# A change to a kernel

A Trainium2 kernel in raw Bass. Each change is traced through the code before it is run; then its result is given, and at the end why.

## The inputs

From the reference program:

~~~python
D_MODEL = 1024
BATCH = 1
SEQ = 512
DEPTH = 1
DEC_BATCH = 8
DEC_SEQ = 16
PAST_LEN = 128
CHUNK = 64
N_HEADS = 8
HEAD_DIM = 64
V_DIM = 2 * HEAD_DIM
QK_WIDTH = N_HEADS * 2 * HEAD_DIM
ATTN_WIDTH = N_HEADS * V_DIM
ATTN_SCALE = HEAD_DIM ** -0.5
Q_BLOCK = 128
C_CONV = D_MODEL
CONV_K = 31
SPLITS = [QK_WIDTH, 2 * QK_WIDTH, 2 * QK_WIDTH + ATTN_WIDTH, 2 * QK_WIDTH + ATTN_WIDTH + 2 * C_CONV]
W_IN_COLS = SPLITS[-1] + 2 * D_MODEL
PEER_HEADS = 8
N_KEYS = 128
N_EXPERTS = N_KEYS * N_KEYS
PEER_TOPK = 16
D_KEY = 256
D_KEY_HALF = D_KEY // 2
PEER_BLOCK = 128
EPS = 1e-6
NEG_INF = -1e30
kernel_name = "chunk_causal_diffattn_conformer_peer"
_drawn_inputs = setup_inputs
def setup_inputs(seed: int = 0) -> dict:
    key = jax.random.key(seed)
    ks = jax.random.split(key, 32)
    f32 = jnp.float32
    def nrm(k, shape, scale):
        return jax.random.normal(k, shape, f32) * scale
    L = DEPTH
    return {
        "x_prompt": nrm(ks[0], (BATCH, SEQ, D_MODEL), 1.0),
        "x_sample": nrm(ks[1], (DEC_BATCH, DEC_SEQ, D_MODEL), 1.0),
        "cache_k": nrm(ks[2], (L, DEC_BATCH, PAST_LEN, N_HEADS, 2, HEAD_DIM), 1.0),
        "cache_v": nrm(ks[3], (L, DEC_BATCH, PAST_LEN, N_HEADS, V_DIM), 1.0),
        "cache_conv": nrm(ks[4], (L, DEC_BATCH, CONV_K - 1, C_CONV), 1.0),
        "g_mix": 1.0 + nrm(ks[5], (L, D_MODEL), 0.02),
        "w_in": nrm(ks[6], (L, D_MODEL, W_IN_COLS), D_MODEL ** -0.5),
        "b_gate": nrm(ks[7], (L, 2 * D_MODEL), 0.01),
        "g_qn": 1.0 + nrm(ks[8], (L, HEAD_DIM), 0.02),
        "g_kn": 1.0 + nrm(ks[9], (L, HEAD_DIM), 0.02),
        "lam_q1": nrm(ks[10], (L, HEAD_DIM), 0.1),
        "lam_k1": nrm(ks[11], (L, HEAD_DIM), 0.1),
        "lam_q2": nrm(ks[12], (L, HEAD_DIM), 0.1),
        "lam_k2": nrm(ks[13], (L, HEAD_DIM), 0.1),
        "g_sub": 1.0 + nrm(ks[14], (L, V_DIM), 0.02),
        "w_attn_out": nrm(ks[15], (L, ATTN_WIDTH, D_MODEL), ATTN_WIDTH ** -0.5),
        "w_dw": nrm(ks[16], (L, CONV_K, 1, C_CONV), CONV_K ** -0.5),
        "b_dw": nrm(ks[17], (L, C_CONV), 0.01),
        "g_cln": 1.0 + nrm(ks[18], (L, C_CONV), 0.02),
        "b_cln": nrm(ks[19], (L, C_CONV), 0.01),
        "w_conv_out": nrm(ks[20], (L, C_CONV, D_MODEL), C_CONV ** -0.5),
        "w_out": nrm(ks[21], (L, D_MODEL, D_MODEL), D_MODEL ** -0.5),
        "g_ffn": 1.0 + nrm(ks[22], (L, D_MODEL), 0.02),
        "w_pq": nrm(ks[23], (L, D_MODEL, PEER_HEADS * D_KEY), D_MODEL ** -0.5),
        "sub_keys": nrm(ks[24], (L, PEER_HEADS, 2, N_KEYS, D_KEY_HALF), D_KEY_HALF ** -0.5),
        "expert_u": nrm(ks[25], (L, N_EXPERTS, D_MODEL), D_MODEL ** -0.5),
        "expert_v": nrm(ks[26], (L, N_EXPERTS, D_MODEL), PEER_HEADS ** -0.5),
    }
def setup_inputs(seed=0):
    import zlib
    import numpy as np
    out = dict(_drawn_inputs(seed))
    spreads = {}
    factors = {'b_gate': 6.527,
     'g_qn': 3.113,
     'lam_q1': 132.067,
     'g_sub': 37.352,
     'b_dw': 3.855,
     'g_cln': 43.871,
     'b_cln': 83.431,
     'lam_q2': 28.728,
     'g_ffn': 16.35,
     'lam_k2': 8.0}
    for name, (base, spread) in spreads.items():
        noise = np.random.default_rng([zlib.crc32(name.encode()), seed]).standard_normal(out[name].shape)
        drawn = base * np.exp(spread * noise) if base else spread * noise
        out[name] = __import__('jax').numpy.asarray(drawn.astype(out[name].dtype))
    for name, factor in factors.items():
        out[name] = (out[name] * factor).astype(out[name].dtype)
    return out
~~~

## The kernel

This version passes the check below. Parts that the changes do not touch are left out, as marked.

~~~python
import math
from contextlib import ExitStack
import concourse.bass as bass
from concourse import mybir
ALU = mybir.AluOpType
ACT = mybir.ActivationFunctionType
AX_X = mybir.AxisListType.X
F32 = mybir.dt.float32
U32 = mybir.dt.uint32
P = 128
D = 1024
DT = D // P
PROMPT = 512
TOK = 640
TILES = TOK // P
# ... lines 16 to 21 left out
TAPS = 31
HIST = TAPS - 1
# ... lines 24 to 27 left out
PH = 8
TOPK = 16
NKEYS = 128
T_OF = (256, 256, STREAMS * NEW)
# ... lines 32 to 40 left out
W_RING = 3
# ... lines 42 to 45 left out
GATHERS = TILES * PH * TOPK
PER_TILE = PH * TOPK
IDX_RING = 4
ROUTES = TILES * PH
C_GMIX, C_BGATE, C_BDW, C_GCLN, C_BCLN, C_GSUB, C_GQ, C_M, C_NM, C_EPS = 0, 8, 24, 32, 40, 48, 49, 51, 52, 53
C_I32, C_DW = 54, 86
COLS = C_DW + DT * TAPS
R_LAM, R_IOTA, R_GFFN = 0, 4 * DH, 4 * DH + TOPK
ROWS = R_GFFN
# ... lines 55 to 73 left out
class Chain:
    def __init__(self, eng, sem):
        self.eng, self.sem, self.n = eng, sem, 0
    def did(self, instruction):
        self.n += 1
        instruction.then_inc(self.sem, 1)
    def settled(self):
        self.eng.wait_ge(self.sem, self.n)
    def restart(self):
        self.settled()
        self.eng.sem_clear(self.sem)
# ... lines 85 to 91 left out
class Weave:
# ... lines 93 to 96 left out
    def go_on(self):
        pieces = 0
        while True:
            if self.route < self.scored and pieces < 2 and self.i >= TOPK * (self.route - 2) + 3 * self.piece - 3:
                self.search(self.route, self.piece)
                self.piece += 1
                pieces += 1
                if self.piece == PIECES:
                    self.route, self.piece = self.route + 1, 0
            elif self.i < min(int(self.due), TOPK * self.route):
                if self.i == PER_TILE * (self.held + 1):
                    self.held += 1
                    self.due = self.i - HOLD
# ... lines 110 to 116 left out
        self.go_on()
        self.due = min(self.due, self.i + 4.0)
    def close(self):
        while self.i < GATHERS:
# ... lines 121 to 127 stand in the diff
COST_ONORM = (1.5, 1.5, 1)
PIECES = 6
ATTEND_STEPS = (19, 19, 19)
class Front:
# ... lines 132 to 139 left out
def walk(do, gather, search, mark=None):
    weave = Weave(gather, search)
    pay = weave.pay
# ... lines 143 to 146 left out
    for g in range(GROUPS):
# ... lines 148 to 153 left out
        for s in range(12):
# ... lines 155 to 160 left out
            elif s < 9:
                do("qk_out", g, s - 1)
            else:
                do("values_out", g, s - 9)
# ... lines 165 to 170 stand in the diff
        do("values_out", g, 3)
        for s in range(ATTEND_STEPS[g]):
            if s < 2 * DT:
                do("diags", g, s // 2, s % 2)
# ... lines 175 to 179 left out
            elif s == 2 * DT:
                do("conv_end", g)
        if mark:
            mark(("attended", g), weave.i)
# ... lines 184 to 207 left out
        def scored(h):
            do("scores_out", g, h)
            weave.scored = PH * FIRST_TILE[g] + (h + 1 if h < PH - 1 else PH * NT[g])
# ... lines 211 to 227 left out
        if mark:
            mark(("routed", g), weave.i)
    weave.close()
    gather(GATHERS)
    gather(GATHERS + 1)
H_AT = 124
def item_of(i):
    tile, q = divmod(i, PER_TILE)
    return i + tile + (q >= H_AT)
def h_item(tile):
# ... lines 238 to 262 stand in the diff
            y_p, y_s, k_p, v_p, c_p, k_s, v_s, c_s):
    def sb(name, n):
        return ctx.enter_context(nc.sbuf_tensor(name, [P, n], F32))
    def sem(name):
        return ctx.enter_context(nc.semaphore(name))
    cols, rows_t, consts, lam, small = sb("cols", COLS), sb("rows", ROWS), sb("consts", 3 * P), sb("lam", 8), sb("small", 96)
    xn_r, qo_r, y_r = sb("xn", 2048), sb("qo", 2048), sb("y", 2048)
    u_r = sb("u", DT * U_T)
    kT_r, v_r = sb("kT", 4096), sb("v", 4096)
    w_r = sb("w", W_RING * 2048)
    uv_r, xs4 = sb("uv", FIRST_SLOTS * 2048), sb("xs4", 4 * D)
    res_r, idx_r = sb("res", IDX_RING * 16), sb("idx", IDX_RING * 16)
    wst_r = sb("wst", 2 * 128)
    work, srch = sb("work", 3072), sb("srch", 1200)
    sq_r, rz_r = sb("sq", 2 * 512), sb("rz", 2 * 512)
    psum = ctx.enter_context(nc.psum_tensor("psum", [P, 8, 512], F32))
    hx = nc.dram_tensor("hx", (TOK, 2 * D), F32).ap()
    scs = nc.dram_tensor("scs", (PH, P, TILES, 2 * NKEYS), F32).ap()
    ident, ones, halves = consts[:, 0:P], consts[:, P:2 * P], consts[:, 2 * P:3 * P]
    by_group = lambda r: [r[:, 0:DT * T].rearrange("p (c t) -> p c t", c=DT) for T in T_OF]
    by_tile = lambda r: [r[:, 0:n * D].rearrange("p (i n) -> p i n", i=n) for n in NT]
# ... lines 284 to 290 stand in the diff
    bd_r = u_r[:, 0:2048]
    bd = bd_r.rearrange("p (s r) -> p s r", s=STREAMS)
    v = v_r[:, :].rearrange("p (i n) -> p i n", i=4)
    v_s_r = y_r[:, 1024:2048]
    us_r = kT_r[:, 0:DT * STREAMS * U_S]
# ... lines 296 to 298 left out
    uv = [r[:, s * 2048:(s + 1) * 2048] for r, n in ((uv_r, FIRST_SLOTS), (v_r, 2), (kT_r, 2), (w_r, W_RING)) for s in range(n)]
    ck = [w_r[:, s * 2048:s * 2048 + 1024].rearrange("p (h t) -> p h t", h=HEADS) for s in range(W_RING)]
    cv = [w_r[:, s * 2048 + 1024:(s + 1) * 2048].rearrange("p (h e) -> p h e", h=HEADS) for s in range(W_RING)]
    xs = xs4[:, :].rearrange("p (j n) -> p j n", j=4)
    sq = [sq_r[:, s * 512:(s + 1) * 512] for s in range(2)]
    rz = [rz_r[:, s * 512:(s + 1) * 512] for s in range(2)]
    res = [res_r[:, 16 * n:16 * n + 16].rearrange("p (j c) -> p j c", j=4) for n in range(IDX_RING)]
    idx = [idx_r[:, 16 * n:16 * n + 16].bitcast(U32) for n in range(IDX_RING)]
    wst = [wst_r[:, s * 128:(s + 1) * 128].rearrange("p (j t) -> p j t", j=4) for s in range(2)]
# ... lines 308 to 326 left out
    gffn = work[:, 0:D]
# ... lines 328 to 335 left out
    a_act = [small[:, 72 + 4 * s:76 + 4 * s] for s in range(2)]
    w4 = small[:, 80:84]
    minus_lam, row_sign, gsub = lam[:, 4:5], lam[:, 5:6], lam[:, 7:8]
    col = lambda c: cols[:, c:c + 1]
    w_dw = cols[:, C_DW:C_DW + DT * TAPS].rearrange("p (c k) -> p c k", c=DT)
# ... lines 341 to 345 left out
    s_lg, s_T = [psum[:, b, 0:256] for b in (4, 5)], [psum[:, b, 0:256] for b in (2, 3)]
    s_o = psum[:, 7, 256:320]
    p_lg = lambda u: psum[:, 2 + u % 3, :]
# ... lines 349 to 355 stand in the diff
    k_stored, v_stored, c_stored, y_stored = [sem(n) for n in ("k_stored", "v_stored", "c_stored", "y_stored")]
    hx_stored = [sem(f"hx_stored{n}") for n in range(TILES)]
    bd_zero, hist_zero, bd_ready, lam_sum, lam_exp, lam_ready = [sem(n) for n in (
        "bd_zero", "hist_zero", "bd_ready", "lam_sum", "lam_exp", "lam_ready")]
    blk_ps, blk_act, blk_dve = sem("blk_ps"), sem("blk_act"), sem("blk_dve")
    sq_ready, sq_used, aux_ps, aux_read, root_ready, rz_used = [sem(n) for n in ("sq_ready", "sq_used", "aux_ps", "aux_read", "root_ready", "rz_used")]
    xn_ready, gate_ready, tap, tail_kept, diag_made, diag_used, conv_ps, conv_added = [sem(n) for n in (
        "xn_ready", "gate_ready", "tap", "tail_kept", "diag_made", "diag_used", "conv_ps", "conv_added")]
    s_ps, s_max, s_exp, s_prob, s_pT, s_pTs, s_out, s_done = [sem("s_" + n) for n in (
        "logits", "max_ready", "exp_ready", "probs", "probsT_ps", "probsT", "out_ps", "out_done")]
    p_ps, p_max, p_exp, p_prob, p_pT, p_pTs, p_out, p_done, p_masked = [sem("p_" + n) for n in (
        "logits", "max_ready", "exp_ready", "probs", "probsT_ps", "probsT", "out_ps", "out_done", "masked")]
    s_masked = sem("s_masked")
    o_ready, y_cent, y_norm, y_ready, m_ready = [sem(n) for n in ("o_ready", "y_cent", "y_norm", "y_ready", "m_ready")]
    r_sq, r_ln, r_std, x2_ready, x2T_ps, x2T_done = [sem(n) for n in ("r_sq", "r_ln", "r_std", "x2_ready", "x2T_ps", "x2T_done")]
    sc_ready, best_ready, exp_ready, ig_ready, sp_ps, sp_done, idx_ready = [sem(n) for n in (
        "sc_ready", "best_ready", "gate_exp", "ig_ready", "sp_ps", "sp_done", "idx_ready")]
    dots, acted, diag_ready, v_used, y_done = [sem(n) for n in ("dots", "acted", "diag_ready", "v_used", "y_done")]
    dve_did = sem("dve_did")
# ... lines 375 to 378 left out
    def _(sp):
        sp.dma_start(xn_r[:, 0:DT * T_OF[0]], xT[:, 0:DT * T_OF[0]]).then_inc(xT_in, 16)
        sp.dma_start(consts[:, :], consts_d).then_inc(consts_in, 16)
        sp.dma_start(cols[:, :], cols_d).then_inc(consts_in, 16)
        sp.dma_start(rows_t[:, :], rows_d[:, 0:ROWS]).then_inc(consts_in, 16)
# ... lines 384 to 391 left out
        for at in range(W_RING, LOADS):
            before, n = block_at(at - W_RING), block_at(at)
            if before is None:
                sp.wait_ge(s_out, 2 * (at - W_RING - FIRST_CACHE) + 2)
            else:
                sp.wait_ge(blk_ps, before + 1)
            if n is not None and n % BLOCKS == PQ + 2:
                sp.dma_start(u_r[:, 0:2048], keys_d).then_inc(keys_in, 16)
            load(at)
            if n is None:
                continue
            g, b = divmod(n, BLOCKS)
            if b == 2:
                o = DT * sum(T_OF[:g])
                sp.dma_start(xn_r[:, 0:DT * T_OF[g]], xT[:, o:o + DT * T_OF[g]]).then_inc(xT_in, 16)
            if b == 2 and g == LIVE:
                sp.wait_ge(p_ps, 64)
                sp.wait_ge(k_stored, 16)
                sp.dma_start(us_r, hist).then_inc(hist_in, 16)
            if b == OUT + 2:
                sp.dma_start(h_t[g], x[FIRST_ROW[g]:FIRST_ROW[g] + T_OF[g], :].rearrange("(i p) n -> p i n", p=P)).then_inc(x_in, 16)
                sp.dma_start(gffn, rows_d[:, R_GFFN:R_GFFN + D]).then_inc(gffn_in, 16)
    @block.gpsimd
    def _(pool):
        nc.gpsimd.memset(u[:, :, 0:HIST], 0.0).then_inc(hist_zero, 1)
        def free(m):
            b = BEFORE[m]
            if b is not None:
                tile, q = divmod(b, PER_TILE + 1)
                if q == H_AT:
                    pool.wait_ge(y_stored, 16 * (tile + 1))
                else:
                    pool.wait_ge(v_used, (PER_TILE * tile + q - (q > H_AT)) // 4 + 1)
            elif SLOT[m] >= FIRST_SLOTS + 4:
                pool.wait_ge(blk_ps, GROUPS * BLOCKS)
# ... lines 427 to 433 stand in the diff
            tile, q = divmod(i, PER_TILE)
            h, c = divmod(q, TOPK)
            kq, j = divmod(c, 4)
            if q == H_AT:
                m = h_item(tile)
                free(m)
                pool.wait_ge(hx_stored[tile], 32)
                pool.dma_start(uv[SLOT[m]][:, 0:D], hx[tile * P:(tile + 1) * P, 0:D]).then_inc(uv_landed[SLOT[m]], 16)
            k = PH * tile + h
            m = item_of(i)
# ... lines 444 to 446 left out
            nc.gpsimd.indirect_dma_start(out=uv[SLOT[m]], out_offset=None, in_=exp_uv,
                                         in_offset=bass.IndirectOffsetOnAxis(ap=idx[k % IDX_RING][:, 4 * j + kq:4 * j + kq + 1], axis=0)
                                         ).then_inc(uv_landed[SLOT[m]], 16)
# ... lines 450 to 454 left out
    def _(pe):
        front = Front()
        pe.wait_ge(consts_in, 48)
# ... lines 458 to 461 left out
        def by_channel(n, g, part, rows_of, first=False):
            T = T_OF[g]
            if part == 0:
                begin(n)
            for k in range(DT):
                if first and part == 0:
                    pe.wait_ge(xn_ready, DT * g + k + 1)
                last = nc.tensor.matmul(bank(n)[:, part * T:(part + 1) * T], wslot[position(n) % W_RING][:, k, part * P:(part + 1) * P],
                                        rows_of[:, k, :], start=(k == 0), stop=(k == DT - 1))
            if part == 1:
                last.then_inc(blk_ps, 1)
        def by_token(n, g, part, rows_of):
# ... lines 474 to 479 left out
            for t, k in steps:
                last = nc.tensor.matmul(bank(n)[:, t * 256:(t + 1) * 256], rows_of[:, k, t * P:(t + 1) * P], wslot[position(n) % W_RING][:, k, :],
                                        start=(k == 0), stop=(k == DT - 1))
            if part == 1:
                last.then_inc(blk_ps, 1)
# ... lines 485 to 489 left out
        def square_sum(a, s, n, weights):
            pe.wait_ge(sq_ready, s + 1)
            aux_free(a)
            nc.tensor.matmul(aux(a)[:, 0:n], weights, sq[s % 2][:, 0:n], start=True, stop=True).then_inc(aux_ps, 1)
        @front.part
        def norm(g):
# ... lines 496 to 499 left out
            for c in range(DT):
                pe.wait_ge(sq_ready, SQUARES * g + c + 1)
                last = nc.tensor.matmul(aux(a)[:, 0:T], ones, sq[c % 2][:, 0:T], start=(c == 0), stop=(c == DT - 1)).then_inc(sq_used, 1)
# ... lines 503 to 517 left out
        def values(g, i, part):
            by_token(block_number(g, V + i), g, part, xn[g])
        in_7 = {"spreads": 0, "heads": 0, "streams": 0}
        def spread_read():
            pe.wait_ge(sp_done, in_7["spreads"])
# ... lines 523 to 526 left out
        def attend_streams(k):
            def logits(n):
# ... lines 529 to 539 left out
                for k in range(4):
# ... lines 541 to 543 left out
                    last = nc.tensor.matmul(s_lg[n % 2][32 * k:32 * k + 32, P:2 * P], lhsT, kT_s[:, h, :], start=True, stop=True)
                last.then_inc(s_ps, 1)
# ... lines 546 to 551 left out
            def weighted(n):
# ... lines 553 to 557 left out
                for k in range(4):
# ... lines 559 to 561 left out
                    last = nc.tensor.matmul(out, v_s_r[:, h * P:(h + 1) * P], sT[n % 2][:, 1, k, :], start=False, stop=True)
                last.then_inc(s_out, 1)
# ... lines 564 to 570 left out
        def attend_prompt(g, k):
# ... lines 572 to 586 left out
            def turn(n):
# ... lines 588 to 590 left out
                for c in range(2 * g + n % 2 + 1):
                    last = nc.tensor.transpose(p_T[:, c * P:(c + 1) * P], probs[n % 2][:, 0, c * P:(c + 1) * P], ident)
                last.then_inc(p_pT, 1)
            def weighted(n):
# ... lines 595 to 600 left out
                for c in range(tiles):
                    last = nc.tensor.matmul(p_o[:, t * P:(t + 1) * P], v[:, c, h * P:(h + 1) * P], diffT[n % 2][:, c * P:(c + 1) * P],
                                            start=(c == 0), stop=(c == tiles - 1))
                last.then_inc(p_out, 1)
# ... lines 605 to 618 left out
        def lnsum(g):
# ... lines 620 to 626 left out
            for j in range(DT):
                last = nc.tensor.matmul(aux(a)[:, 0:T_OF[g]], ones, y[g][:, j, :], start=(j == 0), stop=(j == DT - 1))
            last.then_inc(aux_ps, 1)
# ... lines 630 to 661 left out
        def rows(g):
            for t in range(NT[g]):
# ... lines 664 to 668 left out
                for k in range(DT):
                    last = nc.tensor.transpose(psum[:, 5 + k // 4, (k % 4) * P:(k % 4 + 1) * P], x2[g][:, t, k * P:(k + 1) * P], ident)
                last.then_inc(x2T_ps, 1)
# ... lines 672 to 677 left out
        def scores(g, h):
            a = AUX * g + RZ + h
            T = T_OF[g]
# ... lines 681 to 683 left out
            for t in range(NT[g]):
                for part in range(2):
                    last = nc.tensor.matmul(aux(a)[:, t * 256 + part * P:t * 256 + (part + 1) * P], qs[h % 2][:, part * T + t * P:part * T + (t + 1) * P],
                                            keys[:, h, part * P:(part + 1) * P], start=True, stop=True)
            last.then_inc(aux_ps, 1)
        def search(n, piece):
# ... lines 690 to 696 left out
            for j in range(4):
                for a in range(4):
                    last = nc.tensor.matmul(spread_ps[32 * a:32 * a + 32, j, :, :], ident[:, 32 * j:32 * j + 32], by_rank[:, a, :, :],
                                            start=True, stop=True)
            last.then_inc(sp_ps, 1)
        def gather(i):
# ... lines 703 to 705 left out
            pe.wait_ge(diag_ready, k + 1)
            if k % 32 == 0 and k > 0:
                pe.wait_ge(y_done, k // 32)
            for s in range(2):
                for j in range(4):
                    last = nc.tensor.matmul(psum[32 * j:32 * j + 32, s, :], wst[k % 2][:, j, :], uv[SLOT[item_of(4 * k + j)]][:, D + s * 512:D + (s + 1) * 512],
                                            start=(k % 32 == 0), stop=(k % 32 == 31))
            last.then_inc(v_used, 1)
        @front.part
        def conv(g, j, part):
            T, M = T_OF[g], chunks(g)
            if j == 0 and part == 0:
                if g == LIVE:
                    pe.wait_ge(hist_in, 16)
                elif g == 0:
# ... lines 721 to 734 left out
    def _(act):
        front = Front()
        act.wait_ge(lam_sum, 1)
        nc.scalar.activation(lam[:, 2:4], lam[:, 0:2], ACT.Exp).then_inc(lam_exp, 1)
        table = [None]
        def exp_and_log():
            if table[0] != "natural_log_exp_and_others":
# ... lines 742 to 748 stand in the diff
                if r < 8:
                    act.wait_ge(sq_used, 16 * before + r + 1)
                elif r < 16:
                    act.wait_ge(aux_ps, AUX * before + 2 + r - 8)
                elif r < 24:
                    act.wait_ge(aux_ps, AUX * before + 11 + r - 16)
                else:
                    act.wait_ge(sq_used, 16 * before + 8 + r - 24 + 1)
# ... lines 757 to 766 stand in the diff
        @front.part
        def norm(g):
            act.wait_ge(xT_in, 16 * (g + 1))
            for c in range(DT):
                square(SQUARES * g + c, xn[g][:, c, :], T_OF[g])
            root(g, 0, T_OF[g], 1.0 / D)
        @front.part
# ... lines 774 to 783 stand in the diff
            n = block_number(g, QK + i)
            T = T_OF[g]
            act.wait_ge(blk_ps, n + 1)
# ... lines 787 to 790 left out
            if i == 0 and g >= 1:
                for tile in range(FIRST_TILE[g]):
                    act.wait_ge(hx_stored[tile], 32)
            if i < 4:
                dst = q_o[g][:, h:h + 2, :]
            elif g == LIVE:
# ... lines 797 to 803 left out
        @front.part
        def values_out(g, i):
            n = block_number(g, V + i)
# ... lines 807 to 812 stand in the diff
            else:
                nc.scalar.activation(v[:, first:first + 2, i * 256:(i + 1) * 256], bank(n)[:, 0:512].rearrange("p (i n) -> p i n", i=2),
                                     ACT.Copy).then_inc(blk_act, 1)
# ... lines 816 to 818 left out
            if i == 3 and g == 1:
                act.wait_ge(head_ready, 8 * (g + 1))
                act.dma_start(k_p, kT_r[:, :]).then_inc(k_stored, 16)
# ... lines 822 to 830 left out
            if i == 2 and g == LIVE:
                act.wait_ge(bd_zero, 1)
                act.wait_ge(head_ready, 8 * g + 4)
                for m in range(2):
                    part = slice(m * DH, (m + 1) * DH)
                    nc.scalar.activation(bd_r.rearrange("p (s h m q) -> p s h m q", s=STREAMS, h=HEADS, m=2)[part, :, :, m, :],
# ... lines 837 to 846 stand in the diff
                s, half = divmod(n, 2)
                act.wait_ge(s_out, n + 1)
                if n == 0:
                    act.wait_ge(bd_ready, 2)
                nc.scalar.activation(q_o[LIVE][:, 4 * half:4 * half + 4, NEW * s:NEW * (s + 1)], s_o.rearrange("p (h q) -> p h q", h=4),
                                     ACT.Copy).then_inc(s_done, 1)
        def attend_prompt(g, k):
# ... lines 854 to 863 stand in the diff
            if 2 <= k < 18:
                c = k - 2
                n = (2 * g + c % 2 + 1) * P
# ... lines 867 to 884 left out
        def lnsum(g):
# ... lines 886 to 889 left out
            nc.scalar.activation(rz[r % 2][:, 0:T], aux(a)[:, 0:T], ACT.Copy, scale=1.0 / D).then_inc(aux_read, 1)
# ... lines 891 to 902 left out
        def lnsq(g):
            T = T_OF[g]
            for j in range(DT):
                act.wait_ge(y_cent, DT * g + j + 1)
# ... lines 907 to 923 stand in the diff
        def rows(g):
            act.wait_ge(blk_dve, emptied(block_number(g, OUT + 3)))
            for t in range(NT[g]):
# ... lines 927 to 933 left out
                exp_and_log()
                nc.scalar.activation(hstd, ss, ACT.Ln, scale=1.0 / D, bias=eps).then_inc(r_ln, 1)
                act.wait_ge(r_ln, n + 1)
                nc.scalar.activation(rstd, hstd, ACT.Exp, scale=-0.5).then_inc(r_std, 1)
                act.dma_start(hx[n * P:(n + 1) * P, 0:D], h_t[g][:, t, :]).then_inc(hx_stored[n], 16)
                act.wait_ge(x2_ready, n + 1)
                act.dma_start(hx[n * P:(n + 1) * P, D:2 * D], x2[g][:, t, :]).then_inc(hx_stored[n], 16)
                act.wait_ge(x2T_ps, n + 1)
# ... lines 942 to 947 stand in the diff
            T = T_OF[g]
            act.wait_ge(blk_ps, n + 1)
            if h >= 2:
# ... lines 951 to 964 left out
        def search(n, piece):
            tile, h = divmod(n, PH)
            if piece == 0:
                stored = 8 * (tile // 2) + h
                act.wait_ge(sc_stored[stored % 2], 16 * (stored // 2 + 1))
                if n >= 2:
# ... lines 971 to 994 stand in the diff
        @front.part
        def diags(g, j, part):
            if j == 0 and part == 0:
# ... lines 998 to 1007 left out
        def conv(g, j, part):
            if j == DT - 1 and part == TAP_PARTS - 1 and g == 1:
                act.wait_ge(blk_dve, emptied(block_number(g, GLU + 7)))
                act.dma_start(c_p.rearrange("p (c t) -> p c t", c=DT), u[:, :, 256:256 + HIST]).then_inc(c_stored, 16)
        walk(front, gather, search)
    @block.vector
    def _(dve):
        front = Front()
        steps = Chain(dve, dve_did)
        did, settled = steps.did, steps.settled
        dve.wait_ge(consts_in, 48)
        for k in range(2):
            did(nc.vector.tensor_tensor(lam_tmp[:, k * DH:(k + 1) * DH], rows_t[:, 2 * k * DH:(2 * k + 1) * DH],
                                        rows_t[:, (2 * k + 1) * DH:(2 * k + 2) * DH], ALU.mult))
        did(nc.vector.tensor_scalar(gsub, col(C_GSUB), 1.0 - LAMBDA_INIT, None, ALU.mult))
        settled()
# ... lines 1024 to 1034 left out
        def norm(g):
            T = T_OF[g]
# ... lines 1037 to 1041 left out
            for c in range(DT):
                last = nc.vector.scalar_tensor_tensor(xn[g][:, c, :], xn[g][:, c, :], col(C_GMIX + c), r[:, 0:T], ALU.mult, ALU.mult)
                last.then_inc(xn_ready, 1)
# ... lines 1045 to 1047 left out
        def glu_out(g, j):
            n = block_number(g, GLU + j)
            T = T_OF[g]
            if j == 0 and g == LIVE:
                dve.wait_ge(hist_in, 16)
# ... lines 1053 to 1057 left out
            if g == LIVE:
                nc.vector.tensor_tensor(u_s[:, j, :, HIST:], bank(n)[:, 0:T].rearrange("p (s t) -> p s t", s=STREAMS),
                                        sq[j % 2][:, 0:T].rearrange("p (s t) -> p s t", s=STREAMS), ALU.mult).then_inc(blk_dve, 1)
            else:
                nc.vector.tensor_tensor(u[:, j, HIST:], bank(n)[:, 0:T], sq[j % 2][:, 0:T], ALU.mult).then_inc(blk_dve, 1)
        @front.part
        def heads(g, i):
            T = T_OF[g]
# ... lines 1066 to 1073 left out
            nc.vector.tensor_tensor(dst, dst, r, ALU.mult).then_inc(head_ready, 1)
# ... lines 1075 to 1084 left out
        def conv(g, j, part):
            T = T_OF[g]
# ... lines 1087 to 1092 left out
            for k in range(DVE_TAPS[g] * part // TAP_PARTS, DVE_TAPS[g] * (part + 1) // TAP_PARTS):
                src = u_s[:, j, :, k:k + NEW] if g == LIVE else u[:, j, k:k + T]
                w = w_dw[:, j, k:k + 1]
                if k == 0:
                    nc.vector.tensor_scalar(dst, src, w, col(C_BDW + j), ALU.mult, ALU.add).then_inc(tap, 1)
                else:
                    dve.wait_ge(tap, taps_before(g) + DVE_TAPS[g] * j + k)
                    nc.vector.scalar_tensor_tensor(dst, src, w, dst, ALU.mult, ALU.add).then_inc(tap, 1)
            if j == DT - 1 and part == TAP_PARTS - 1 and g == 0:
                nc.vector.tensor_copy(tails, u[:, :, 256:256 + HIST]).then_inc(tail_kept, 1)
        def attend_streams(k):
# ... lines 1104 to 1110 left out
            if 1 <= k <= 16:
# ... lines 1112 to 1117 left out
                nc.vector.tensor_scalar(sp_probs[n % 4], sp_probs[n % 4], s_rden[n % 2][:, 1:2], None, ALU.mult).then_inc(s_prob, 1)
            if k < 16:
# ... lines 1120 to 1130 left out
                nc.vector.tensor_scalar(s_nmx[k % 2], s_mx[k % 2], -SCALE, None, ALU.mult).then_inc(s_max, 1)
        def attend_prompt(g, k):
            base = 16 * g
            if 1 <= k <= 16:
# ... lines 1135 to 1141 left out
                nc.vector.scalar_tensor_tensor(probs[c % 2][:, 0, 0:n], probs[c % 2][:, 0, 0:n], rden[c % 2][:, 0:1], probs[c % 2][:, 1, 0:n],
                                               ALU.mult, ALU.add).then_inc(p_prob, 1)
            if k < 16:
# ... lines 1145 to 1154 left out
                nc.vector.tensor_scalar(nmx[k % 2], mx[k % 2], -SCALE, None, ALU.mult).then_inc(p_max, 1)
# ... lines 1156 to 1173 left out
        def onorm(g, h):
            if h >= 1:
                n = HEADS * g + h
                r = root(g, 9 + h)
                nc.vector.scalar_tensor_tensor(q_o[g][:, h - 1, :], q_o[g][:, h - 1, :], gsub, r[:, 0:T_OF[g]], ALU.mult, ALU.mult).then_inc(o_ready, 1)
# ... lines 1179 to 1181 left out
        def lnsq(g):
            T = T_OF[g]
            r = root(g, 18)
            for j in range(DT):
                nc.vector.tensor_tensor(y[g][:, j, :], y[g][:, j, :], r[:, 0:T], ALU.mult).then_inc(y_norm, 1)
# ... lines 1187 to 1190 left out
        def merge_out(g, j):
            n = block_number(g, MERGE + 2 * j + 1)
            T = T_OF[g]
# ... lines 1194 to 1200 left out
            nc.vector.tensor_tensor(both[:, 0:2 * T], bank(n)[:, 0:2 * T], sq[j % 2][:, 0:2 * T], ALU.mult).then_inc(blk_dve, 1)
# ... lines 1202 to 1204 left out
        def out_out(g, i):
            n = block_number(g, OUT + i)
            if i == 0:
                dve.wait_ge(x_in, 16 * (g + 1))
# ... lines 1209 to 1214 left out
        def rows(g):
            for t in range(NT[g]):
# ... lines 1217 to 1219 left out
                nc.vector.scalar_tensor_tensor(x2[g][:, t, :], h_t[g][:, t, :], rstd, gffn, ALU.mult, ALU.mult).then_inc(x2_ready, 1)
        def search(n, piece):
# ... lines 1222 to 1243 left out
            elif piece == 3:
# ... lines 1245 to 1247 left out
                did(nc.vector.tensor_scalar(nb, bs[:, 0:1], -1.0, None, ALU.mult))
                settled()
                nc.vector.max(bs[:, 8:16], cand2).then_inc(best_ready, 1)
                dve.wait_ge(best_ready, n + 1)
                did(nc.vector.max_index(bj[:, 8:16], bs[:, 8:16], cand2))
            elif piece == 4:
                settled()
                did(nc.vector.tensor_scalar(ab[0], bj, 4, None, ALU.logical_shift_right))
                did(nc.vector.tensor_scalar(ab[1], bj, TOPK - 1, None, ALU.bitwise_and))
                settled()
                for k in range(2):
                    did(nc.vector.tensor_tensor(eq[k], ab[k][:, :, None].to_broadcast([P, TOPK, TOPK]),
                                                iota16[:, None, :].to_broadcast([P, TOPK, TOPK]), ALU.is_equal))
                settled()
                for k in range(2):
                    did(nc.vector.tensor_tensor(eq[k], eq[k], ti[:, k:k + 1, :].to_broadcast([P, TOPK, TOPK]), ALU.mult))
                settled()
                for k in range(2):
                    did(nc.vector.tensor_reduce(ij[k], eq[k], AX_X, ALU.add))
                dve.wait_ge(exp_ready, n + 1)
                did(nc.vector.reciprocal(er, esum))
                settled()
                if n >= 4:
                    dve.wait_ge(sp_ps, n - 3)
                did(nc.vector.tensor_scalar(ig[n % 4][:, 16:32], ex, er, None, ALU.mult))
                did(nc.vector.scalar_tensor_tensor(ig[n % 4][:, 0:16], ij[0], float(NKEYS), ij[1], ALU.mult, ALU.add))
                settled()
                dve.sem_inc(ig_ready, 1)
            elif piece == 5:
# ... lines 1277 to 1312 stand in the diff
        encoder(nc, ctx, *args)
def lay_out(inp):
    import numpy as np
    c = np.ascontiguousarray
    f = np.float32
    x = np.concatenate([inp["x_prompt"].reshape(PROMPT, D), inp["x_sample"].reshape(STREAMS * NEW, D)])
# ... lines 1319 to 1322 left out
    cols = np.concatenate([by_column(inp[n][0]) for n in ("g_mix", "b_gate", "b_dw", "g_cln", "b_cln", "g_sub")]
# ... lines 1324 to 1330 left out
    pairs = [(cut(w_in, 3 * D + j * P, P), cut(w_in, 4 * D + j * P, P)) for j in range(DT)]
    pairs += [(cut(w_in, i * 256, P), cut(w_in, i * 256 + P, P)) for i in range(12)]
    for j in range(DT):
        pairs += [(cut(w_in, 5 * D + j * P, P), cut(w_in, 6 * D + j * P, P)), (cut(w_ao, j * P, P), cut(w_co, j * P, P))]
# ... lines 1335 to 1369 left out
~~~

## The check

Each version is built for the chip and then run in the instruction-level simulator with its race detector on. The run must end, and the outputs must be finite and agree with the reference within bounds. A version can fail by a data race, a semaphore race, a deadlock, NaN or inf, wrong values, a read of memory that it has not written, or a refusal by the build. The simulator fills memory that was never written with NaN and refuses most reads of bytes that still belong to an earlier tile.

## Change 1, to the kernel above

~~~diff
--- before.py
+++ after.py
@@ -121,7 +121,7 @@
             self.due = self.i + 1
             self.go_on()
 GATHERS_PER_US = 0.40
-HOLD = 5
+HOLD = 3
 COST_GLU = (7, 7, 5)
 COST_CONV = (5, 5, 4)
 COST_ATTEND = (5, 6, 6)
@@ -165,6 +165,8 @@
             if s < 8:
                 block("qk", g, s, COST_GLU[g])
             else:
+                if mark and s == 8:
+                    mark(("values", g), weave.i)
                 block("values", g, s - 8, COST_GLU[g])
             if 2 <= s < 10:
                 do("sums", g, s - 2)
@@ -238,25 +240,33 @@
     return (PER_TILE + 1) * tile + H_AT
 ITEMS = GATHERS + TILES
 FIRST_SLOTS = 9
+EARLY = FIRST_SLOTS + 1
+def quad_of(m):
+    tile, q = divmod(m, PER_TILE + 1)
+    return (PER_TILE * tile + q - (q > H_AT)) // 4
 def slot_plan():
     marks = {}
     skip = lambda *_: None
     walk(skip, skip, skip, mark=lambda name, i: marks.__setitem__(name, i))
     grown = [(item_of(marks["attended", 1] + 9), 2), (item_of(marks["attended", LIVE] + 12), 2), (item_of(marks["routed", LIVE] + 12), 3)]
-    last = {s: None for s in range(FIRST_SLOTS)}
+    last = {s: None for s in (*range(FIRST_SLOTS), EARLY)}
+    end = item_of(marks["values", 1] - 9)
     released = lambda m: m if m % (PER_TILE + 1) != H_AT else m + 16
     slots, before = [], []
     for m in range(ITEMS):
+        if m == end:
+            early = last.pop(EARLY)
         while grown and m >= grown[0][0]:
             for _ in range(grown.pop(0)[1]):
                 last[len(last)] = None
-        new = [s for s in last if last[s] is None]
-        s = new[0] if new else min(last, key=lambda k: released(last[k]))
+        open_to = [s for s in last if m >= end or s != EARLY or m % (PER_TILE + 1) != H_AT]
+        new = [s for s in open_to if last[s] is None]
+        s = new[0] if new else min(open_to, key=lambda k: released(last[k]))
         slots.append(s)
         before.append(last[s])
         last[s] = m
-    return slots, before, len(last)
-SLOT, BEFORE, SLOTS = slot_plan()
+    return slots, before, len(last), early
+SLOT, BEFORE, SLOTS, EARLY_LAST = slot_plan()
 def landed_in_slot(m):
     return 16 * sum(SLOT[k] == SLOT[m] for k in range(m + 1))
 def encoder(nc, ctx, x, xT, wts, keys_d, cols_d, rows_d, consts_d, caches, hist, exp_uv,
@@ -284,7 +294,7 @@
     xn, q_o, y = by_group(xn_r), by_group(qo_r), by_group(y_r)
     h_t, x2 = by_tile(y_r), by_tile(qo_r)
     u = u_r[:, :].rearrange("p (c t) -> p c t", c=DT)
-    tails = v_r[:, 2048:2048 + DT * HIST].rearrange("p (c t) -> p c t", c=DT)
+    tails = kT_r[:, 256:256 + DT * HIST].rearrange("p (c t) -> p c t", c=DT)
     kT = kT_r[:, :].rearrange("p (h t) -> p h t", h=HEADS)
     kT_s = xn_r[:, 1024:2048].rearrange("p (h t) -> p h t", h=HEADS)
     m_of = [u_r[:, 0:2048].rearrange("p (c t) -> p c t", c=DT)] * 2 + [qo_r[:, 1024:2048].rearrange("p (c t) -> p c t", c=DT)]
@@ -349,7 +359,8 @@
     p_T, p_o = psum[:, 5, :], psum[:, 7, 256:512]
     spread_ps = psum[:, 7, 0:32].rearrange("p (j k c) -> p j k c", j=4, k=2)
     keys_in, gffn_in, head_ready = sem("keys_in"), sem("gffn_in"), sem("head_ready")
-    consts_in, hist_in, xT_in, x_in, xs_in = [sem(n) for n in ("consts_in", "hist_in", "xT_in", "x_in", "xs_in")]
+    consts_in, hist_in, xT_in, x_in = [sem(n) for n in ("consts_in", "hist_in", "xT_in", "x_in")]
+    xs_in = [sem(f"xs_in{j}") for j in range(4)]
     sc_stored, sc_landed = [[sem(f"{n}{s}") for s in range(2)] for n in ("sc_stored", "sc_landed")]
     w_landed = [sem(f"w_landed{s}") for s in range(W_RING)]
     uv_landed = [sem(f"uv_landed{s}") for s in range(SLOTS)]
@@ -427,7 +438,7 @@
             elif SLOT[m] >= FIRST_SLOTS + 2:
                 pool.wait_ge(conv_added, GROUPS * DT)
                 pool.wait_ge(c_stored, 32)
-            elif SLOT[m] >= FIRST_SLOTS:
+            elif SLOT[m] >= FIRST_SLOTS and m > EARLY_LAST:
                 pool.wait_ge(p_out, 32)
                 pool.wait_ge(v_stored, 32)
         for i in range(GATHERS):
@@ -742,7 +753,9 @@
                 table[0] = "natural_log_exp_and_others"
                 nc.scalar.preload_act_table_set(table[0])
         def own_table(name):
-            table[0] = name
+            if table[0] != name:
+                table[0] = name
+                nc.scalar.preload_act_table_set(name)
         def square(s, src, n):
             if s >= 2:
                 before, r = divmod(s - 2, SQUARES)
@@ -757,10 +770,10 @@
             nc.scalar.activation(sq[s % 2][:, 0:n], src, ACT.Square).then_inc(sq_ready, 1)
         def root(g, i, n, scale):
             a, r = AUX * g + i, RZ * g + i
+            exp_and_log()
             act.wait_ge(aux_ps, a + 1)
             if r >= 2:
                 act.wait_ge(rz_used, r - 1)
-            exp_and_log()
             nc.scalar.activation(rz[r % 2][:, 0:n], aux(a)[:, 0:n], ACT.Ln, scale=scale, bias=eps).then_inc(aux_read, 1)
             act.wait_ge(aux_read, a + 1)
             nc.scalar.activation(rz[r % 2][:, 0:n], rz[r % 2][:, 0:n], ACT.Exp, scale=-0.5).then_inc(root_ready, 1)
@@ -774,10 +787,10 @@
         def glu_out(g, j):
             n = block_number(g, GLU + j)
             T = T_OF[g]
+            own_table("sigmoid_and_others")
             act.wait_ge(blk_ps, n + 1)
             if j >= 2:
                 act.wait_ge(blk_dve, emptied(n - 2))
-            own_table("sigmoid")
             nc.scalar.activation(sq[j % 2][:, 0:T], bank(n)[:, T:2 * T], ACT.Sigmoid).then_inc(gate_ready, 1)
         @front.part
         def qk_out(g, i):
@@ -807,6 +820,8 @@
             first = 2 * g
             if i == 0 and g == LIVE:
                 act.wait_ge(hx_stored[3], 32)
+            if i == 0 and g == 1:
+                act.wait_ge(v_used, quad_of(EARLY_LAST) + 1)
             act.wait_ge(blk_ps, n + 1)
             if g == LIVE:
                 nc.scalar.activation(v_s_r[:, i * 256:(i + 1) * 256], bank(n)[:, 0:256], ACT.Copy).then_inc(blk_act, 1)
@@ -837,10 +852,10 @@
                                          q_o[g].rearrange("p h (s q) -> p s h q", s=STREAMS)[part], ACT.Copy).then_inc(bd_ready, 1)
         def attend_streams(k):
             if k < 16:
+                exp_and_log()
                 act.wait_ge(s_max, k + 1)
                 if k >= 4:
                     act.wait_ge(s_pT, k - 3)
-                exp_and_log()
                 nc.scalar.activation(sp_probs[k % 4], s_lg[k % 2], ACT.Exp, bias=s_nmx[k % 2], scale=SCALE, accum_out=s_den[k % 2]).then_inc(s_exp, 1)
             if k >= 3 and k < 19:
                 n = k - 3
@@ -854,10 +869,10 @@
             base = 16 * g
             if k < 16:
                 n = (2 * g + k % 2 + 1) * P
+                exp_and_log()
                 act.wait_ge(p_max, base + k + 1)
                 if k >= 2:
                     act.wait_ge(p_pT, base + k - 1)
-                exp_and_log()
                 for j in range(2):
                     nc.scalar.activation(probs[k % 2][:, j, 0:n], p_lg(2 * (base + k) + j)[:, 0:n], ACT.Exp,
                                          bias=nmx[k % 2][:, j:j + 1], scale=SCALE, accum_out=den[k % 2][:, j:j + 1]).then_inc(p_exp, 1)
@@ -907,17 +922,17 @@
                 square(SQUARES * g + 24 + j, y[g][:, j, :], T)
             root(g, 18, T, 1.0 / D)
             for j in range(DT):
+                own_table("silu_and_others")
                 act.wait_ge(y_norm, DT * g + j + 1)
-                own_table("silu")
                 nc.scalar.activation(y[g][:, j, :], y[g][:, j, :], ACT.Silu, bias=col(C_BCLN + j), scale=col(C_GCLN + j)).then_inc(y_ready, 1)
         @front.part
         def gates_out(g, j):
             n = block_number(g, MERGE + 2 * j)
             T = T_OF[g]
+            own_table("sigmoid_and_others")
             act.wait_ge(blk_ps, n + 1)
             if j >= 2:
                 act.wait_ge(blk_dve, emptied(n - 3))
-            own_table("sigmoid")
             nc.scalar.activation(sq[j % 2][:, 0:T], bank(n)[:, 0:T], ACT.Sigmoid, bias=col(C_BGATE + j))
             nc.scalar.activation(sq[j % 2][:, T:2 * T], bank(n)[:, T:2 * T], ACT.Sigmoid, bias=col(C_BGATE + DT + j)).then_inc(blk_act, 1)
         @front.part
@@ -942,6 +957,7 @@
                 for c in range(2):
                     last = nc.scalar.activation(xn[g][:, 4 * c:4 * c + 4, t * P:(t + 1) * P], psum[:, 5 + c, :].rearrange("p (c t) -> p c t", c=4), ACT.Copy)
                 last.then_inc(x2T_done, 1)
+                stored[0] += 1
         @front.part
         def query_out(g, h):
             n = block_number(g, PQ + h)
@@ -971,24 +987,32 @@
                     act.wait_ge(best_ready, n - 1)
                 act.dma_start(sc[n % 2].rearrange("p m k -> p (m k)"), scs[h, :, tile, :]).then_inc(sc_landed[n % 2], 16)
             elif piece == 3:
+                exp_and_log()
                 act.wait_ge(best_ready, n + 1)
-                exp_and_log()
                 nc.scalar.activation(ex, bs, ACT.Exp, bias=nb, accum_out=esum).then_inc(exp_ready, 1)
+        stored, loaded = [0], [0]
+        def reload(pieces):
+            while loaded[0] < pieces:
+                tile, j = divmod(loaded[0], 4)
+                act.wait_ge(hx_stored[tile], 32)
+                if tile >= 1:
+                    act.wait_ge(dots, PER_TILE * (tile - 1) + H_AT + j + 1)
+                for a in range(4):
+                    act.dma_start(xs[32 * a:32 * a + 32, j, :], hx[tile * P + 32 * j:tile * P + 32 * j + 32, D:2 * D]).then_inc(xs_in[j], 16)
+                loaded[0] += 1
         def gather(i):
             tile, q = divmod(i, PER_TILE)
             if i % 4 == 0 and i > 0:
                 k = i // 4 - 1
+                own_table("gelu_apprx_tanh_and_others")
                 act.wait_ge(dots, 4 * k + 4)
                 if k >= 2:
                     act.wait_ge(diag_ready, k - 1)
-                own_table("gelu")
                 nc.scalar.activation(a_act[k % 2], a_dot[k % 2], ACT.Gelu_apprx_tanh).then_inc(acted, 1)
+            if q > H_AT and tile + 1 < stored[0]:
+                reload(4 * (tile + 1) + q - H_AT)
             if q == 0 and tile < TILES:
-                act.wait_ge(hx_stored[tile], 32)
-                if tile >= 1:
-                    act.wait_ge(dots, PER_TILE * tile)
-                for a in range(4):
-                    act.dma_start(xs[32 * a:32 * a + 32, :, :], hx[tile * P:(tile + 1) * P, D:2 * D].rearrange("(j t) n -> t j n", j=4)).then_inc(xs_in, 16)
+                reload(4 * (tile + 1))
             if (q == 7 and tile >= 1) or i == GATHERS + 1:
                 act.wait_ge(y_done, tile)
                 act.dma_start(y_s if tile == TILES else y_p[(tile - 1) * P:tile * P, :], uv[SLOT[h_item(tile - 1)]][:, 0:D]).then_inc(y_stored, 16)
@@ -1277,36 +1301,39 @@
                 dve.wait_ge(sp_ps, n + 1)
                 nc.vector.tensor_copy(res[n % IDX_RING], spread_ps[:, :, 1, :]).then_inc(sp_done, 1)
                 nc.vector.tensor_copy(idx[n % IDX_RING].rearrange("p (j c) -> p j c", j=4), spread_ps[:, :, 0, :]).then_inc(idx_ready, 1)
+        def weights(k):
+            n = k // 4
+            dve.wait_ge(acted, k + 1)
+            dve.wait_ge(sp_done, n + 1)
+            did(nc.vector.tensor_tensor(w4, a_act[k % 2], res[n % IDX_RING][:, :, k % 4], ALU.mult))
+            settled()
+            if k >= 2:
+                dve.wait_ge(v_used, k - 1)
+            nc.vector.tensor_tensor(wst[k % 2], cols[:, None, C_I32:C_I32 + 32].to_broadcast([P, 4, 32]), w4[:, :, None].to_broadcast([P, 4, 32]),
+                                    ALU.mult).then_inc(diag_ready, 1)
         def gather(i):
             tile, q = divmod(i, PER_TILE)
-            if i % 4 == 0 and i > 0:
-                k = i // 4 - 1
-                n = k // 4
-                dve.wait_ge(acted, k + 1)
-                dve.wait_ge(sp_done, n + 1)
-                did(nc.vector.tensor_tensor(w4, a_act[k % 2], res[n % IDX_RING][:, :, k % 4], ALU.mult))
-                settled()
-                if k >= 2:
-                    dve.wait_ge(v_used, k - 1)
-                nc.vector.tensor_tensor(wst[k % 2], cols[:, None, C_I32:C_I32 + 32].to_broadcast([P, 4, 32]), w4[:, :, None].to_broadcast([P, 4, 32]),
-                                        ALU.mult).then_inc(diag_ready, 1)
             if (q == 5 and tile >= 1) or i == GATHERS + 1:
                 m = h_item(tile - 1)
                 dve.wait_ge(v_used, 32 * tile)
                 dve.wait_ge(uv_landed[SLOT[m]], landed_in_slot(m))
                 both = uv[SLOT[m]][:, 0:D].rearrange("p (s n) -> p s n", s=2)
                 nc.vector.tensor_tensor(both, both, acc, ALU.add).then_inc(y_done, 1)
+            if i == GATHERS:
+                weights(GATHERS // 4 - 1)
             if i >= GATHERS:
                 return
-            if q == 0:
-                dve.wait_ge(xs_in, 64 * (tile + 1))
             k, j = divmod(i, 4)
+            if q < 4:
+                dve.wait_ge(xs_in[j], 64 * (tile + 1))
             if k >= 2 and j == 0:
                 dve.wait_ge(acted, k - 1)
             m = item_of(i)
             dve.wait_ge(uv_landed[SLOT[m]], landed_in_slot(m))
             row = uv[SLOT[m]][:, 0:D]
             nc.vector.tensor_tensor_reduce(row, row, xs[:, j, :], 1.0, 0.0, ALU.mult, ALU.add, a_dot[k % 2][:, j:j + 1]).then_inc(dots, 1)
+            if j == 0 and k >= 1:
+                weights(k - 1)
         walk(front, gather, search)
 def program(nc, *args):
     with ExitStack() as ctx:
~~~

### Trace

1. Hunks in order.
 - `HOLD` 5→3.
 - A mark `("values", g)` at `s == 8`.
 - `slot_plan` adds slot `EARLY` = 10 until `end`; `quad_of` and `EARLY_LAST` are new.
 - `tails` moves from `v_r[2048:]` to `kT_r[256:496]`.
 - `xs_in` becomes four semaphores.
 - Pool's `free` skips the wait for `m <= EARLY_LAST`.
 - `own_table` preloads named sets, and table calls move ahead of waits.
 - ACT `values_out` gains a `v_used` wait.
 - `rows` counts `stored`; `reload` splits the xs load by j.
 - DVE `weights(k)` moves behind the dot of item 4k+4.

2. `HOLD` and the mark. `self.due = self.i - HOLD` only shifts where gathers stand in the common walk. PE, ACT, DVE and `slot_plan` use the same `walk`, so the orders agree. The mark does not alter the weave.

3. Which bytes are slot 10? `uv` lists 9 slots of `uv_r`, then two of `v_r`, so slot 10 is `v_r[:, 2048:4096]`, that is `v[:, 2:4]`. Group 0 writes `v[:, first:first + 2]` with `first = 0`, and its attention reads c in 0..1. The old tenant, `tails`, has left. In the printed lines nothing else is there before group 1's values.

4. Plan dictionary. Keys start as 0..8 and 10. At `m == end` key 10 is popped, leaving 9 keys; `last[len(last)]` then gives 9 and 10, later 11, 12, then 13..15. Numbering stays right, provided `end` precedes `grown[0][0]`: "values",1 is marked before "attended",1, and `end` subtracts 9. Could `end` be negative, leaving `early` unbound? Group 1 pays for 8 GLU blocks and 8 qk blocks first, cost 7 each at 0.40 per µs, roughly 45 gathers. So `end` is at least about 36.

5. First early gather: `BEFORE` is None and `m > EARLY_LAST` is false, so there is no wait; step 3 shows nothing to wait for. Later early items wait on `v_used` of the previous holder. After regrowth `BEFORE` is None again and `m > EARLY_LAST`, so `p_out` 32 and `v_stored` 32 are waited for. `landed_in_slot` counts both lives of slot 10 in one running total, matching its one semaphore.

6. Does ACT's overwrite wait for the early gathers? `act.wait_ge(v_used, quad_of(EARLY_LAST) + 1)` stands before group 1's first V write. The quad's PE read follows `diag_ready`, which follows the dots that read and write the D half. H items are kept off the slot by `open_to`, so `v_used` is the full release condition.

7. Can that wait hang? With mark M, the last early item is at most M−10, its quad k ≤ (M−10)//4. ACT's gelu and DVE's weights for k stand at gather 4k+4 ≤ M−6, before the mark. PE's issue index is in a left-out line; since `gather(GATHERS+1)` is the last call and 159 is the last quad, a lag of at most 4k+5 ≤ M−5 is implied. Every needed instruction precedes `values_out(1, 0)` on its own queue.

8. `tails` in `kT_r[256:496]` is head 0, t 256..495. Group 0 uses t below 256 of each head: `heads` works on T=256 columns and attention reads n ≤ 256. The first printed-order overwriter is group 1's `qk_out` at i ≥ 4. The tails reader is in a left-out line. It had to stand before group 1's values already, and the GLU stage, where `u` is refilled, is the natural place. ACT's `glu_out` for j = 7 waits `blk_dve` of j = 5, a later DVE instruction than a j = 0 refill; the Trainium skill calls VectorE a strict FIFO. ACT then proceeds to qk i = 4. `us_r` and slots 11, 12 come much later. Exposure remains only in the unseen line.

9. `xs` layout. Old: partition 32a+t, column j = row 32j+t. New: `xs[32a.., j, :]` from rows `tile*P + 32j..+32`. Same bytes; each `xs_in[j]` gains 4×16 = 64 per tile, and DVE waits `64 * (tile + 1)` at q = j < 4.

10. Reload overwrite. For next tile T, piece j waits `dots >= 128(T−1)+124+j+1`. The last reader of column j in tile T−1 is q = 124+j, whose count is exactly that. Trips: q=125 loads j=0 after 125 dots, q=126 j=1, q=127 j=2, next q=0 loads j=3 after 128. Each awaited dot is one item back in the walk, so no cycle. The increments for T follow dots that already consumed tile T−1's 64, so no wait can be met by mixed increments short of the full count.

11. `stored`. It is incremented inside the row-tile loop after both hx DMAs are issued, and `reload` waits `hx_stored[tile]` 32. Tile 0 enters at i=0 by `reload(4)`. For tile 4, `5 < stored[0]` is false, and at i = 640 `tile < TILES` is false. The lists are defined before `walk` calls anything.

12. `weights` behind the dot. Dot 4k must land before weights(k−1). Could the slot of item 4k wait for that quad? With one of nine slots held by H, item 4k replaces item 4k−8, quad k−2, whose weights ran at gather 4k−4. No cycle. At q = 4 of tile t, weights(32t) waits `v_used` 32t−1; at q = 5 the sum waits 32t, with weights(32t−1) done at q = 0. At the end, i = 640 runs weights(159), and i = 641 sums after `v_used` 160.

13. Hazards in the move: `a_dot[k%2]` is guarded by `acted, k - 1`; `a_act` by ACT's `diag_ready, k - 1`, raised after w4 was formed; `wst` by `v_used, k - 1`. Is `res[n % 4]` overwritten early? Route n+4 piece 5 needs i ≥ 16(n+2)+12, while the last weights of n run at 16(n+1). The order holds.

14. Tables. Between each moved `exp_and_log`/`own_table` and its activation there are only waits. Copy and Square are fillers in every set. The Trainium skill names `sigmoid_and_others` and a separate gelu_apprx_tanh set; it does not give a `silu_and_others` name. An unknown name would be refused by the build; this is the residual doubt on names. The ids follow the pattern of the name already used.

15. Weighing. No printed line yields a race, cycle or wrong index. The riskiest access is the gather into `v_r`'s upper half before group 1's values, closed by ACT's `v_used` wait and by `m > EARLY_LAST` on regrowth. Next come the tails reader in an unseen line and the set names. The forecast is a pass.

Verdict before the run: it passes the check (chance of passing: 77 in 100).

### Result

The version passed the check. It also gave the right result on a Trainium2 chip.

## Why change 1 passed

A near version deadlocked:

~~~text
DeadlockException: Deadlock detected!
simulate(): machine quiescent with 37 timeline(s) still parked — deadlock:
  Core 0: PE is stuck at I-10348 (Matmult, kernel.py:722): diag_ready (Sem204) is 159 and must be >= 160. Everything found on this core that adds to it has run; DVE I-20030 (TensorTensor, kernel.py:1312) is the last in program order.
  Core 0: SP is stuck at I-20052 (EventSemaphore, just after kernel.py:400): barrier_Pool_Activation_PE_DVE_SP_release (Sem97) is 0 and must be >= 1. PL I-20055 (EventSemaphore) would add 4, but com
~~~

From that version to this one:

~~~diff
--- before.py
+++ after.py
@@ -1320,4 +1320,6 @@
                 both = uv[SLOT[m]][:, 0:D].rearrange("p (s n) -> p s n", s=2)
                 nc.vector.tensor_tensor(both, both, acc, ALU.add).then_inc(y_done, 1)
+            if i == GATHERS:
+                weights(GATHERS // 4 - 1)
             if i >= GATHERS:
                 return
~~~

The edit that the near version left incomplete moves each quad's weights behind a later dot. Inside the gather, `weights(k - 1)` runs only where `j == 0 and k >= 1`, below `if i >= GATHERS: return`. With 5 × 128 = 640 gathers, the last such trip is i = 636, k = 159, which runs `weights(158)`. Quad 159 has no following dot, so its weights need their own place: `if i == GATHERS: weights(GATHERS // 4 - 1)`, which runs weights(159) at i = 640. The sum at i = 641 then waits `v_used` for 32 × 5 = 160.

The near version lacks that line. Its message agrees: PE waits in a Matmult for `diag_ready` >= 160 and finds 159. `weights` alone raises `diag_ready` in the printed code, once per quad, and `pe.wait_ge(diag_ready, k + 1)` with k = 159 asks for 160. The message adds that every increment found has run, the last a DVE TensorTensor, likely the `wst` product of weights(158). SP's barrier wait is likely a consequence.

The deciding rule comes from the code: 160 waits need 160 increments. In the kernel before the change the weights stood at the top of `gather` under `i % 4 == 0 and i > 0`, ahead of the return, so i = 640 served quad 159. The version also gave the right result on the chip.

The trace in hindsight. Step 12 decided it: "i = 640 runs weights(159), and i = 641 sums after `v_used` 160", both recounted and right.

Step 14's "Copy and Square are fillers in every set" goes beyond the Trainium skill, which lists relu, copy, identity and abs; Square was a guess. Step 4's "roughly 45 gathers" is an estimate resting partly on left-out lines of the walk (16 × 7 × 0.40 = 44.8). Step 7's PE lag and step 8's reader of `tails` also rest on left-out lines.

The result settles the doubt about the name `silu_and_others`, which the build took, and shows no fault at the `tails` reader in the run.

To carry over. When per-group work in a loop is moved behind the next group's first item, and the loop returns early on its end calls, run the last group by hand and compare the count of increments with the highest wait: the last group has no successor and needs its own call.
